# A change to a kernel

A Trainium2 kernel in raw Bass. Each change is traced through the code before it is run; then its result is given, and at the end why.

## The inputs

From the reference program:

~~~python
D_MODEL = 2048
BATCH = 1
SEQ = 256
DEPTH = 1
DIFF_HEADS = 8
DIFF_D = 64
NSA_HEADS = 8
NSA_KV = 2
NSA_GROUP = NSA_HEADS // NSA_KV
NSA_DK = 128
NSA_DV = 128
CMP_LEN = 32
CMP_STRIDE = 16
CMP_HIDDEN = 256
SLC_LEN = 64
SLC_TOPK = 16
WINDOW = 512
N_BUCKETS = 32
MAX_DISTANCE = 128
D_FF = 5632
CONV_W = 3
Q_BLOCK = 128
EPS = 1e-6
NEG = -1e30
FORCE = 1e30
TINY = 1e-30
DIFF_QK = DIFF_HEADS * 2 * DIFF_D
DIFF_V = DIFF_HEADS * 2 * DIFF_D
NSA_Q = NSA_HEADS * NSA_DK
NSA_K = NSA_KV * NSA_DK
NSA_V = NSA_KV * NSA_DV
N_GATES = NSA_HEADS * 3
SPLIT_SIZES = (DIFF_QK, DIFF_QK, DIFF_V, NSA_Q, NSA_K, NSA_V, NSA_K, NSA_V, NSA_K, NSA_V, N_GATES)
IN_COLS = 2 * DIFF_QK + DIFF_V + NSA_Q + 3 * (NSA_K + NSA_V) + N_GATES
MIX_WIDTH = DIFF_HEADS * 2 * DIFF_D + NSA_HEADS * NSA_DV
ATTN_WIDTH = D_MODEL // 2
HEAD_DIM = 64
N_Q_HEADS = ATTN_WIDTH // HEAD_DIM
N_KV_HEADS = 2
GROUP = N_Q_HEADS // N_KV_HEADS
KV_WIDTH = N_KV_HEADS * HEAD_DIM
WINDOW_2 = 128
BLOCK = 128
def setup_inputs(seed=0):
    out = dict(first_inputs(seed))
    for name, value in second_inputs(seed + 1).items():
        if name != "x":
            out[name + "_2"] = value
    return out
def setup_inputs(seed=0):
    import zlib
    import numpy as np
    out = dict(_drawn_inputs(seed))
    spreads = {}
    factors = {'lambda_q2': 8.0,
     'cmp_pos_k': 8.0,
     'conv_b': 5.884,
     'rnn_lb_logits_2': 8.0,
     'rnn_norm_gain_2': 3.908}
    for name, (base, spread) in spreads.items():
        noise = np.random.default_rng([zlib.crc32(name.encode()), seed]).standard_normal(out[name].shape)
        drawn = base * np.exp(spread * noise) if base else spread * noise
        out[name] = __import__('jax').numpy.asarray(drawn.astype(out[name].dtype))
    for name, factor in factors.items():
        out[name] = (out[name] * factor).astype(out[name].dtype)
    return out
~~~

## The kernel

This version passes the check below. Parts that the changes do not touch are left out, as marked.

~~~python
import math
import numpy as np
import concourse.bass as bass
from concourse import mybir
from contextlib import ExitStack
F32 = mybir.dt.float32
F32R = mybir.dt.float32r
ALU = mybir.AluOpType
ACT = mybir.ActivationFunctionType
AX = mybir.AxisListType
P = 128
D = 2048
S = 256
# ... lines 14 to 23 left out
CMP_LEN, CMP_STRIDE, HID = 32, 16, 256
# ... lines 25 to 49 left out
def plan():
    out, n, acc, up = {}, 0, 0, 0
    order = [("in1", "tok", 12, 8), ("cmp", "raw", 1, 16), ("out1", "tok", 4, 8),
             ("up1a", "feat", 12, FT), ("down1a", "tok", 4, 12), ("up1b", "feat", 10, FT), ("down1b", "tok", 4, 10),
             ("in2", "tok", 11, 8), ("out2", "tok", 4, 8),
             ("up2a", "feat", 8, FT), ("down2a", "tok", 4, 16), ("up2b", "feat", 8, FT), ("down2b", "tok", 4, 16)]
    for name, kind, blocks, tiles in order:
        out[name] = Gemm(kind, n, blocks, tiles, up if kind == "feat" else acc, int(name in ("up1b", "down1b", "up2b", "down2b")))
# ... lines 58 to 69 left out
def shape_constants():
    i = np.arange(P)
    c = {}
    c["ident"] = np.eye(P, dtype=np.float32)
# ... lines 74 to 109 left out
def build(nc, w, out, scratch, roots):
# ... lines 111 to 113 left out
    def ev(name):
        if name not in sems:
            sems[name] = ctx.enter_context(nc.semaphore(name))
        return sems[name]
    with ctx:
# ... lines 119 to 124 left out
        ident = sb("ident", [P, P])
        grow = sb("grow", [P, D])
        cols = sb("cols", [P, 96])
        posT = sb("posT", [P, 2, CMP_LEN])
        convT = sb("convT", [P, 4, 2 * F1 // P])
# ... lines 130 to 145 left out
        part = sb("part", [P, 2, HID], F32, mixer1)
# ... lines 147 to 152 left out
        hankel = grow[:, :].rearrange("p (h j) -> p h j", h=8)
# ... lines 154 to 159 left out
        blocks = grow[:, :].rearrange("p (v l g c) -> p v l g c", v=2, l=CMP_LEN, g=NKV)
# ... lines 161 to 201 left out
        lowsum = grow[:, 0:4 * S].rearrange("p (a s) -> p a s", a=4)
        post = grow[:, 4 * S:8 * S].rearrange("p (a s) -> p a s", a=4)
        PS = ctx.enter_context(nc.psum_tensor("PS", [P, 8, 512], F32))
# ... lines 205 to 228 left out
        WT = {"in1": (w["w_in"][0], 0), "out1": (w["w_out"][0], 0),
              "down1a": (w["w_down"][0], 0), "down1b": (w["w_down"][0], 24),
              "in2": (w["w_in_2"][0], 0), "out2": (w["w_out_2"][0], 0),
# ... lines 232 to 234 left out
        PAIRS = {"in1": 5, "out1": 2, "down1a": 2, "down1b": 0, "in2": 5, "out2": 2, "down2a": 2, "down2b": 2}
# ... lines 236 to 240 left out
        def tok_order(eng, name, tile, take, before, defer, extra, ahead, beside=None):
# ... lines 242 to 282 left out
        def _(sp):
# ... lines 284 to 286 left out
            def tok_block(name, i, b, base):
                m, k0 = WT[name]
                col, _, _, wd = place(name, i, b)
# ... lines 290 to 316 left out
            tok("out1")
# ... lines 318 to 320 left out
            tok("down1b")
            tok("in2")
            tok("out2")
# ... lines 324 to 333 left out
        def _(pool):
# ... lines 335 to 386 left out
            pool.dma_start(grow[:, :], w["post_mix_norm"][0:1, :].broadcast_to((P, D))).then_inc(ev("grow_in"), 16)
# ... lines 388 to 392 left out
            pool.dma_start(grow[:, :], w["post_ffn_norm"][0:1, :].broadcast_to((P, D))).then_inc(ev("grow_in"), 16)
            inv_sqrt(5, small[:, 4:6], small[:, 2:4], 2)
            pool.wait_ge(ev("resid"), 4 * TT)
            pool.dma_start(grow[:, :], w["mix_post_gain_2"][0:1, :].broadcast_to((P, D))).then_inc(ev("grow_in"), 16)
# ... lines 397 to 407 left out
            pool.dma_start(grow[:, :], w["mlp_post_gain_2"][0:1, :].broadcast_to((P, D))).then_inc(ev("grow_in"), 16)
# ... lines 409 to 412 left out
        NORMED = {"out1": 0, "down1b": 1, "out2": 2, "down2b": 3}
# ... lines 414 to 416 left out
        def _(act):
# ... lines 418 to 424 left out
            def tok(name, dst, before=None, defer=False, then_first=None, beside=None):
# ... lines 426 to 434 left out
                def take(i, b):
                    col, nb, bank, wd = place(name, i, b)
# ... lines 437 to 443 left out
                    if name in NORMED:
                        for t in range(TT):
                            src = yacc[:, t, span(col, wd)] if dst == "squares of sums" else PS[:, 2 * bank + t, 0:wd]
                            last = nc.scalar.activation(junk[:, 2 * bank + t, :], src, ACT.Square, accum_out=parts[:, t, span(nb, 1)])
                        last.then_inc(ev("part"), 1)
                        return
                    for t in range(TT):
                        rs = small[:, 4 + t:5 + t] if name == "in2" else 1.0
                        last = nc.scalar.activation(dst[:, t, span(col, wd)], PS[:, 4 * g.turned + 2 * bank + t, 0:wd], ACT.Copy, scale=rs)
# ... lines 453 to 457 left out
                if name not in NORMED:
# ... lines 459 to 477 left out
            def feat(name, conv, before=None, beside=None):
# ... lines 479 to 490 left out
                def first_tap(i):
# ... lines 492 to 494 left out
                    for a in range(4):
                        f = i * 2 + (2 * (g.acc if name == "up1b" else 0) + a % 2 + F1 // P * (a // 2))
                        nc.scalar.activation(post[:, a, :], pre[:, a, 2:2 + S], ACT.Identity,
                                             scale=convT[:, 2, span(f, 1)], bias=convT[:, 3, span(f, 1)])\
# ... lines 499 to 529 left out
                def tail(part):
                    if part == 0:
                        low_sums(g.blocks - 1, 1)
                    if part == 1 and conv:
                        first_tap(g.blocks - 1)
                    if part == 2:
# ... lines 536 to 541 left out
            act.dma_start(ident[:, :], w["ident"]).then_inc(ev("ident_in"), 16)
# ... lines 543 to 561 left out
            def compress(s):
                if s in (4, 8):
                    v = s // 4 - 1
                    act.wait_ge(ev("tile_used"), used(G["cmp"].first + STAGES * (v + 1)))
                    nc.scalar.activation(part[:, v, :], PS[:, 6 + v, 0:HID], ACT.Copy).then_inc(ev("part_out"), 1)
# ... lines 567 to 592 left out
            first_tiles("out1")
# ... lines 594 to 600 left out
            tok("out1", "squares", then_first="up1a")
# ... lines 602 to 605 left out
            tok("down1b", "squares of sums", before=last_up, then_first="in2")
# ... lines 607 to 667 left out
            first_tiles("out2")
# ... lines 669 to 675 left out
            tok("out2", "squares", then_first="up2a")
# ... lines 677 to 682 left out
        def _(dve):
# ... lines 684 to 689 left out
            def tok(name, add, before=None, extra=None, then_first=None, beside=None):
# ... lines 691 to 697 left out
                def take(i, b):
                    col, nb, bank, wd = place(name, i, b)
                    if add:
                        dve.wait_ge(ev("tile_used"), used((nb + 1) * g.tiles + g.first))
                        for t in range(TT):
                            last = nc.vector.tensor_tensor(yacc[:, t, span(col, wd)], PS[:, 4 * g.turned + 2 * bank + t, 0:wd],
                                                           yacc[:, t, span(col, wd)], ALU.add)
                        last.then_inc(ev("acc_free"), 1)
                    dve.wait_ge(ev("grow_in"), 16 * (NORMED[name] + 1))
                    dve.wait_ge(ev("part"), nb + (4 * NORMED[name] + 1))
                    for t in range(TT):
                        src = yacc[:, t, span(col, wd)] if add else PS[:, 2 * bank + t, 0:wd]
                        last = nc.vector.tensor_tensor(yacc[:, t, span(col, wd)], src, grow[:, span(col, wd)], ALU.mult)
                    if not add:
                        last.then_inc(ev("acc_free"), 1)
                tok_order(dve, name, tile, take if name in NORMED else None, before, False, extra,
                          None if then_first is None else lambda: first_tiles(then_first), beside)
            def feat(name, conv, before=None, beside=None):
# ... lines 716 to 732 left out
                def taps(i):
                    for tap, name_ in ((1, "tap_mid"), (0, "conv_done")):
# ... lines 735 to 738 left out
                        for a in range(4):
                            f = i * 2 + (2 * (g.acc if name == "up1b" else 0) + a % 2 + F1 // P * (a // 2))
                            last = nc.vector.scalar_tensor_tensor(post[:, a, :], pre[:, a, tap:tap + S],
                                                                  convT[:, tap, span(f, 1)], post[:, a, :],
# ... lines 743 to 779 left out
                def tail(part):
                    if part == 0:
                        join(g.blocks - 1, 1)
                    if part == 1 and conv:
                        taps(g.blocks - 1)
                    if part == 2:
# ... lines 786 to 791 left out
            def root_of_x(k, n):
# ... lines 793 to 798 left out
                for t in range(TT):
                    nc.vector.tensor_scalar(diag[:, t, :], ident[:, :], small[:, 4 + t:5 + t], None, ALU.mult)\
# ... lines 801 to 812 left out
            def residual(name, n):
                dve.wait_ge(ev("part"), 4 * NORMED[name] + 4)
# ... lines 815 to 837 left out
            nc.vector.tensor_copy(convT[:, :, :], PS[:, 6, :].rearrange("p (j f) -> p j f", j=4)[:, :, 0:88])
# ... lines 839 to 969 left out
            first_tiles("out1")
# ... lines 971 to 977 left out
            tok("out1", False, then_first="up1a")
            residual("out1", 3)
# ... lines 980 to 984 left out
            dve.wait_ge(ev("acc_free"), 2 + G["down1b"].acc)
            tok("down1b", True, before=last_up, then_first="in2")
            residual("down1b", 5)
# ... lines 988 to 1067 left out
            first_tiles("out2")
# ... lines 1069 to 1080 left out
                nc.vector.tensor_tensor(proj2[:, t, C_IR:C_IR + 1024], proj2[:, t, C_FR:C_FR + 1024],
                                        proj2[:, t, C_GR:C_GR + 1024], ALU.mult).then_inc(ev("mixed2"), 1)
            split_turned("mix2")
            tok("out2", False, then_first="up2a")
            residual("out2", 9)
            split_turned("n4")
            last_up = feat("up2a", False, beside=root_beside(5, 10))
            tok("down2a", False, before=last_up)
            last_up = feat("up2b", False, before=nothing)
            dve.wait_ge(ev("acc_free"), 2 + G["down2b"].acc)
            tok("down2b", True, before=last_up)
            residual("down2b", 11)
        @block.tensor
        def _(pe):
            def tok(name, lhs, up=None, turned=None, extra=None):
                g, pairs = G[name], PAIRS[name]
                T = g.tiles
                def one(i, b, base):
                    _, nb, bank, wd = place(name, i, b)
                    pe.wait_ge(ev("acc_free"), nb + (g.acc + 1))
                    for j in range(T):
                        if turned is not None and b == 0:
                            pe.wait_ge(ev("actlo_" + turned), max(4, TC * (j + 1)))
                        if up is not None and b == 0 and j == T - (2 if up.startswith("up2") else 1):
                            pe.wait_ge(ev("g_lo"), 1 + G[up].acc + G[up].blocks)
                        s = (b * T + j) % SPLITS
                        pe.wait_ge(ev("lo_done"), base + (j + 1 + STAGES))
                        for c in range(TC):
                            k = TC * j + c
                            h, l = whi[:, s, c * wd:(c + 1) * wd], wlo[:, s, c * wd:(c + 1) * wd]
                            for t in range(TT):
                                o = PS[:, 4 * g.turned + 2 * bank + t, 0:wd]
                                ah, al = lhs[:, k, t * P:(t + 1) * P], lhs[:, k, S + t * P:S + (t + 1) * P]
                                nc.tensor.matmul(o, ah, h, start=k == 0, stop=False)
                                nc.tensor.matmul(o, ah, l, start=False, stop=False)
                                last = nc.tensor.matmul(o, al, h, start=False, stop=k == TC * T - 1)
                        last.then_inc(ev("tile_used"), 1)
                if up is not None:
                    pe.wait_ge(ev("pre_done"), 1 + G[up].acc + G[up].blocks)
                    pe.wait_ge(ev("g_lo"), G[up].acc + G[up].blocks)
                if pairs:
                    with pe.Fori(0, pairs) as i:
                        for b in range(2):
                            one(i, b, i * (2 * T) + (g.first + b * T))
                for b in range(2 * pairs, g.blocks):
                    if extra is not None:
                        extra(b)
                    one(None, b, g.first + b * T)
            def feat(name, down=None, turned=None):
                g = G[name]
                with pe.Fori(0, g.blocks // 2) as r:
                    for s in range(2):
                        i = r * 2 + s
                        pe.wait_ge(ev("pre_done"), i + (g.acc + 1))
                        if s == 1 and down is not None:
                            pe.wait_ge(ev("acc_free"), 2 + G[down].acc + G[down].blocks)
                        for j in range(FT):
                            if turned is not None and s == 0:
                                pe.wait_ge(ev("actlo_" + turned), min(FC * (j + 1), KC))
                            pe.wait_ge(ev("lo_done"), i * FT + (g.first + j + 1 + STAGES))
                            for c in range(FC):
                                k = j % (FT // 2) * FC + c
                                for f in range(2):
                                    o = PS[:, 4 * (s ^ g.turned) + 2 * (j // (FT // 2)) + f, :]
                                    at = slice(c * FW + f * P, c * FW + (f + 1) * P)
                                    nc.tensor.matmul(o, whi[:, j % SPLITS, at], actT[:, k, :], start=k == 0, stop=False)
                                    last = nc.tensor.matmul(o[:, S:2 * S], wlo[:, j % SPLITS, at], actT[:, k, 0:S],
                                                            start=False, stop=k == KC - 1)
                            last.then_inc(ev("tile_used"), 1)
            def turn(name, ready, n):
                if ready != "resid":
                    pe.wait_ge(ev(ready), n)
                for c in range(KC):
                    if ready == "resid" and c % 8 == 0:
                        pe.wait_ge(ev("resid"), n + (c // 8 + 1) * TT)
                    for t in range(TT):
                        at = (c % 2) * S + t * P
                        if ready == "diag":
                            last = nc.tensor.matmul(PS[:, c // 2, at:at + P], src_of(name, t, c), diag[:, t, :], start=True, stop=True)
                        else:
# ... lines 1161 to 1166 stand in the diff
            pe.wait_ge(ev("ident_in"), 16)
            pe.wait_ge(ev("vecs_in"), 16 * 7)
            pe.wait_ge(ev("more_vecs_in"), 16 * 7)
            nc.tensor.transpose(PS[:, 7, 0:90], vecs[0:90, 0, :], ident[0:90, 0:90])
            nc.tensor.transpose(PS[:, 7, 128:192], vecs[0:64, 1, :], ident[0:64, 0:64])
            for j in range(4):
                last = nc.tensor.transpose(PS[:, 6, j * P:j * P + 88], vecs[0:88, 2 + j, :], ident[0:88, 0:88])
            last.then_inc(ev("vecs_mm"), 1)
            pe.wait_ge(ev("cols"), 1)
            def bias_rows(b):
                k = b - G["in1"].blocks + 2
                if k >= 0:
                    pe.wait_ge(ev("flip_in"), 16)
                    pe.wait_ge(ev("hankel_in"), 16 * (k + 1))
                    pe.wait_ge(ev("actlo_n1"), KC)
                    if k:
                        pe.wait_ge(ev("bias_done"), 4)
                    for n in range(4):
                        nc.tensor.matmul(PS[:, 4 + n, :], flip, hankel[:, 2 * n:2 * n + 2, :].rearrange("p h j -> p (h j)"),
                                         start=True, stop=True).then_inc(ev("bias_mm"), 1)
            turn("n1", "diag", 2)
            tok("in1", actT, turned="n1", extra=bias_rows)
            pe.wait_ge(ev("acc_free"), 2 + G["in1"].blocks)
            pe.wait_ge(ev("bias_done"), 8)
            COLS = ([C_DQ + c * P for c in range(8)] + [C_DK + c * P for c in range(8)] + [C_NQ + c * P for c in range(8)]
                    + [c0 + g * P for c0 in (C_KC, C_VC, C_KS, C_KW) for g in range(NKV)])
            for m, n in enumerate(TURN1):
                if m >= 8:
                    pe.wait_ge(ev("qt_d" if m % 2 else "qt_a"), (m - 8) // 2 + 1)
                for c in range(2):
                    for t in range(TT):
                        at = COLS[2 * n + c]
                        last = nc.tensor.transpose(PS[:, m % 8, c * S + t * P:c * S + (t + 1) * P],
                                                   proj[:, t, at:at + P], ident[:, :])
                last.then_inc(ev("qt_mm"), 1)
            pe.wait_ge(ev("qt_a"), 8)
            pe.wait_ge(ev("qt_d"), 8)
            def hidden():
                pe.wait_ge(ev("part_out"), 2)
                for n in range(4):
                    last = nc.tensor.matmul(PS[:, 6, n * 32:(n + 1) * 32], part[:, n // 2, n % 2 * P:(n % 2 + 1) * P], stack[:, :],
                                            start=True, stop=True)
                last.then_inc(ev("hidden_mm"), 1)
            def compress(s):
                g = G["cmp"]
                if 1 <= s <= g.tiles // 2:
                    pe.wait_ge(ev("tile_used"), used(g.first + 2 * s))
                    pe.sem_inc(ev("lo_done"), 2)
                if s < g.tiles // 2:
                    v = s // 4
                    pe.wait_ge(ev("blocks_done"), 4 * (v + 1) + 1)
                    for j in (2 * s, 2 * s + 1):
                        pe.wait_ge(ev(f"landed{j % STAGES}"), 16 * ((g.first + j) // STAGES + 1))
                        for l in range(FC):
                            k = FC * (j % STAGES) + l
                            last = nc.tensor.matmul(PS[32 * l:32 * l + 32, 6 + v, 0:HID],
                                                    blocks[:, v, k, :, :].rearrange("p g c -> p (g c)"),
                                                    stage[:, j % STAGES, l * HID:(l + 1) * HID],
                                                    start=j % STAGES == 0, stop=j % STAGES == STAGES - 1)
                        last.then_inc(ev("tile_used"), 1)
                if s == 8:
                    pe.wait_ge(ev("stack_in"), 16)
                    hidden()
                    pe.wait_ge(ev("w2_in"), 32)
                    pe.wait_ge(ev("hid_done"), 1)
                    for a in range(2):
                        nc.tensor.matmul(PS[:, 7, 0:32], w2[:, 0, a, :], hid[:, 0, a, :], start=a == 0, stop=a == 1)
                    for g in range(NKV):
                        for a in range(2):
                            last = nc.tensor.matmul(PS[0:NC, 7, (2 + g) * P:(3 + g) * P], hid[:, 1, a, g * 16:g * 16 + NC],
                                                    w2[:, 1, a, :], start=a == 0, stop=a == 1)
                    last.then_inc(ev("kc_mm"), 1)
                if s == 9:
                    pe.wait_ge(ev("kc_out"), 1)
                    for n in range(HN * TT):
                        h, t = n // TT, n % TT
                        g = h // (HN // NKV)
                        last = nc.tensor.matmul(PS[:, 7, n * 16:n * 16 + NC], QT[:, 16 + h, t * P:(t + 1) * P],
                                                kcT[:, g * 16:g * 16 + NC], start=True, stop=True)
                    last.then_inc(ev("cmp_mm"), 1)
                if s == 10:
                    pe.wait_ge(ev("cmp_probs"), 1)
            def branch(s):
                if s < HD:
                    return [(QT[64 * m:64 * m + 64, s, :], QT[64 * m:64 * m + 64, 8 + s, :]) for m in range(2)], C_DV + s * P
                h, kind = (s - HD) // 2, (s - HD) % 2
                g = h // (HN // NKV)
                return [(QT[:, 16 + h, :], QT[:, 28 + 2 * kind + g, :])], (C_VS, C_VW)[kind] + g * P
            for s in range(NBR + 3):
                if s < NBR:
                    if s >= 2:
                        pe.wait_ge(ev("max1"), s - 1)
                    for m, (q, k) in enumerate(branch(s)[0]):
                        nc.tensor.matmul(PS[:, 2 * (s % 2) + m, 0:P], q[:, 0:P], k[:, 0:P], start=True, stop=True)
                        last = nc.tensor.matmul(PS[:, 2 * (s % 2) + m, P:SK], q[:, P:S], k[:, 0:S], start=True, stop=True)
                    last.then_inc(ev("log_mm1"), 1)
                compress(s)
                if 2 <= s < NBR + 2:
                    r = s - 2
                    pe.wait_ge(ev("probs1"), r + 1)
                    if r >= 1:
                        pe.wait_ge(ev("pt_out1"), r if r <= HD else r - 1)
                    src = probs[:, r % 2, :] if r < HD else scores[:, r % 2, 0, :]
                    for b in range(3):
                        last = nc.tensor.transpose(PS[:, bank_of(4, r), b * P:(b + 1) * P], src[:, b * P:(b + 1) * P], ident[:, :])
                    if r >= HD:
                        last = nc.tensor.transpose(PS[0:NC, bank_of(4, r), SK:SK + P], pcs[:, (r - HD) // 2, (r - HD) % 2, :], ident[:, :])
                    last.then_inc(ev("pt_mm1"), 1)
                if s >= 3:
                    r = s - 3
                    pe.wait_ge(ev("pt_out1"), r + 1)
                    if r >= 1:
                        pe.wait_ge(ev("o_out1"), r if r <= HD else r - 1)
                    v = branch(r)[1]
                    pt, o = probsT[:, r % 2, :], PS[:, bank_of(5, r), :]
                    if r >= HD:
                        nc.tensor.matmul(o[:, 2 * P:3 * P], pcT[:, r % 2, :], vc[:, (r - HD) // HN, :], start=True, stop=True)
                    nc.tensor.matmul(o[:, 0:P], pt[:, 0:P], proj[:, 0, v:v + P], start=True, stop=True)
                    nc.tensor.matmul(o[:, P:2 * P], pt[:, P:2 * P], proj[:, 0, v:v + P], start=True, stop=False)
                    nc.tensor.matmul(o[:, P:2 * P], pt[:, 2 * P:3 * P], proj[:, 1, v:v + P], start=False, stop=True)\
                        .then_inc(ev("pv_mm1"), 1)
# ... lines 1288 to 1299 stand in the diff
            pe.wait_ge(ev("kdup"), 1)
            for m, n in enumerate(TURN2):
                if m >= 8:
                    pe.wait_ge(ev("qt2_d" if m % 2 else "qt2_a"), (m - 8) // 2 + 1)
                for c in range(2):
                    for t in range(TT):
                        if n == 4:
                            src = kdup[:, t, c, :, :].rearrange("p u d -> p (u d)")
                        else:
                            at = C_QA + (2 * n + c) * P if n < 4 else C_QR + (2 * n + c - 16) * P
                            src = proj2[:, t, at:at + P]
                        last = nc.tensor.transpose(PS[:, m % 8, c * S + t * P:c * S + (t + 1) * P], src, ident[:, :])
                last.then_inc(ev("qt2_mm"), 1)
            pe.wait_ge(ev("qt2_a"), 7)
            pe.wait_ge(ev("qt2_d"), 6)
            pe.wait_ge(ev("ln_done"), 1)
            pe.wait_ge(ev("f_done"), 1)
            for n in range(4):
                for k in range(4):
                    h, t = 4 * (n % 2) + k, n // 2
                    last = nc.tensor.transpose(PS[:, n, k * P:(k + 1) * P], lnf[:, h, t * P:(t + 1) * P], ident[:, :])
                last.then_inc(ev("logf_mm"), 1)
            pe.wait_ge(ev("logf_out"), 4)
            def window_scores(s):
                if s >= 1:
                    pe.wait_ge(ev("max2"), s)
                rows = slice(64 * (s % 2), 64 * (s % 2) + 64)
                q, k = QT2[rows, s // 2, :], QT2[rows, 8 + s // (HA // NKV), :]
                nc.tensor.matmul(PS[:, 6, 0:P], q[:, 0:P], k[:, 0:P], start=True, stop=True)
                nc.tensor.matmul(PS[:, 6, P:SK], q[:, P:S], k[:, 0:S], start=True, stop=True).then_inc(ev("log_mm2"), 1)
            def window_turn(r):
                pe.wait_ge(ev("exp2"), r + 1)
                if r >= 1:
                    pe.wait_ge(ev("o_out2"), r)
                for b in range(3):
                    last = nc.tensor.transpose(PS[:, 7, b * P:(b + 1) * P], scores2[:, r % 2, b * P:(b + 1) * P], ident[:, :])
                last.then_inc(ev("pt_mm2"), 1)
            def window_values(r):
                pe.wait_ge(ev("pt_out2"), r + 1)
                v = C_VA + r // (HA // NKV) * 64
                pt, o = probsT2[:, r % 2, :], PS[:, 7, SK:SK + P]
                nc.tensor.matmul(o[:, 0:64], pt[:, 0:P], proj2[:, 0, v:v + 64], start=True, stop=True)
                nc.tensor.matmul(o[:, 64:P], pt[:, P:2 * P], proj2[:, 0, v:v + 64], start=True, stop=False)
                nc.tensor.matmul(o[:, 64:P], pt[:, 2 * P:3 * P], proj2[:, 1, v:v + 64], start=False, stop=True)\
                    .then_inc(ev("pv_mm2"), 1)
            NR = HR * TT
            pe.wait_ge(ev("key_done"), 1)
            pe.wait_ge(ev("mix2_in"), 64)
            def exponents(n):
                h, t = n // TT, n % TT
                if n >= 1:
                    pe.wait_ge(ev("fac"), n)
                lf = logf[:, t, h, :]
                nc.tensor.matmul(PS[:, 0, :], lf, sums[:, 0:4, :].rearrange("p l t -> p (l t)"), start=True, stop=True)
                nc.tensor.matmul(PS[:, 1, 0:3 * P], lf, sums[:, 4:7, :].rearrange("p l t -> p (l t)"), start=True, stop=True)
                nc.tensor.matmul(PS[:, 1, 3 * P:4 * P], lf, sums[:, 7 + t, :], start=True, stop=True).then_inc(ev("exps_mm"), 1)
            exponents(0)
            for n in range(NR + 3):
                if 1 <= n <= NR:
                    r = n - 1
                    h, t = r // TT, r % TT
                    pe.wait_ge(ev("qf"), r + 1)
                    pe.wait_ge(ev("kf"), r + 1)
                    if r >= 1:
                        pe.wait_ge(ev("masked"), r)
                    if t == 1:
                        pe.wait_ge(ev("kcross_done"), h + 1)
                        if h >= 1:
                            pe.wait_ge(ev("cross_out"), h)
                        nc.tensor.matmul(PS[:, 4, 0:P], kcross[:, :], qf[:, 7, :], start=True, stop=True).then_inc(ev("cross_mm"), 1)
                    for l in range(8):
                        lhs = kf[:, l, :] if l < 7 else QT2[:, 24 + h, t * P:(t + 1) * P]
                        rhs = qf[:, l, :] if l < 7 else QT2[:, 16 + h, t * P:(t + 1) * P]
                        last = nc.tensor.matmul(PS[:, 2 + l // 4, (l % 4) * P:(l % 4 + 1) * P], lhs, rhs, start=True, stop=True)
                    last.then_inc(ev("att_mm"), 1)
                if n < HA:
                    window_scores(n)
                if n >= 3:
                    r = n - 3
                    h, t = r // TT, r % TT
                    pe.wait_ge(ev("att_out"), r + 1)
                    if r >= 1:
                        pe.wait_ge(ev("o_out"), r)
                    v = C_IR + h * P
                    if t == 0:
                        nc.tensor.matmul(PS[:, 5, 0:P], attT[:, r % 2, :], proj2[:, 0, v:v + P], start=True, stop=True).then_inc(ev("o_mm"), 1)
                    else:
                        nc.tensor.matmul(PS[:, 5, 0:P], attT[:, r % 2, :], proj2[:, 1, v:v + P], start=True, stop=False)
                        pe.wait_ge(ev("cross_out"), h + 1)
                        nc.tensor.matmul(PS[:, 5, 0:P], crossT[:, :], proj2[:, 0, v:v + P], start=False, stop=True).then_inc(ev("o_mm"), 1)
                if 2 <= n < HA + 2:
                    window_turn(n - 2)
                if n + 1 < NR:
                    exponents(n + 1)
                if 2 <= n < HA + 2:
                    window_values(n - 2)
            pe.wait_ge(ev("o_out"), NR)
# ... lines 1397 to 1402 stand in the diff
            tok("down2a", gT2, "up2a")
            feat("up2b", "down2a")
            tok("down2b", gT2, "up2b")
_INS = ["x", "pre_mix_norm", "w_in", "lambda_q1", "lambda_k1", "lambda_q2", "lambda_k2", "diff_subln", "cmp_pos_k",
        "cmp_pos_v", "cmp_k_w1", "cmp_k_w2", "cmp_v_w1", "cmp_v_w2", "rel_bias", "w_out", "post_mix_norm",
        "pre_ffn_norm", "w_up", "conv_w", "conv_b", "w_down", "post_ffn_norm", "w_in_2", "attn_sinks_2",
        "attn_out_gain_2", "rnn_lb_logits_2", "rnn_norm_gain_2", "w_out_2", "mix_pre_gain_2", "mix_post_gain_2",
        "mlp_pre_gain_2", "mlp_post_gain_2", "w_up_2", "w_down_2"]
def kernel(**inputs):
    import concourse.bacc as bacc
    from concourse.bass_utils import run_bass_kernel_spmd
    nc = bacc.Bacc("TRN2", target_bir_lowering=False, num_devices=1)
    arrays, w = {}, {}
    for name in _INS:
        a = np.ascontiguousarray(inputs[name])
        arrays[f"in_{name}"] = a
        w[name] = nc.dram_tensor(f"in_{name}", a.shape, F32, kind="ExternalInput").ap()
    for name, a in shape_constants().items():
        arrays[f"const_{name}"] = a
        w[name] = nc.dram_tensor(f"const_{name}", a.shape, F32, kind="ExternalInput").ap()
    out = nc.dram_tensor("out", (1, S, D), F32, kind="ExternalOutput").ap()
    scratch = nc.dram_tensor("bias_by_distance", (16, SK), F32, kind="Internal").ap()
    roots = nc.dram_tensor("root_rows", (TT, P), F32, kind="Internal").ap()
    build(nc, w, out, scratch, roots)
    r = run_bass_kernel_spmd(nc, [arrays], core_ids=[0])
    return r.results[0]["out"]
~~~

## The check

Each version is built for the chip and then run in the instruction-level simulator with its race detector on. The run must end, and the outputs must be finite and agree with the reference within bounds. A version can fail by a data race, a semaphore race, a deadlock, NaN or inf, wrong values, a read of memory that it has not written, or a refusal by the build. The simulator fills memory that was never written with NaN and refuses most reads of bytes that still belong to an earlier tile.

## Change 1, to the kernel above

~~~diff
--- before.py
+++ after.py
@@ -1161,6 +1161,10 @@
                             last = nc.tensor.transpose(PS[:, c // 2, at:at + P], src_of(name, t, c), ident[:, :])
                     if c % 2:
                         last.then_inc(ev("turned_" + name), 1)
+            def idle_matmuls(name, bank):
+                pe.wait_ge(ev("part"), 4 * NORMED[name] + 3)
+                for _ in range(9):
+                    nc.tensor.matmul(PS[:, bank, 0:352], ident[:, :], convT[:, :, :].rearrange("p j f -> p (j f)"), start=True, stop=True)
             pe.sem_inc(ev("tile_used"), SPLITS)
             pe.wait_ge(ev("tab_in"), 32)
             nc.tensor.matmul(PS[0:16, 5, 0:SK], tab, hot, start=True, stop=True).then_inc(ev("urow_mm"), 1)
@@ -1288,12 +1292,14 @@
             pe.wait_ge(ev("o_out1"), NBR)
             turn("mix1", "mixed1", 2)
             tok("out1", actT, turned="mix1")
+            idle_matmuls("out1", 4)
             pe.wait_ge(ev("acc_free"), 2 + G["out1"].acc + G["out1"].blocks)
             turn("n2", "resid", 0)
             feat("up1a", turned="n2")
             tok("down1a", gT1, "up1a")
             feat("up1b", "down1a")
             tok("down1b", gT1, "up1b")
+            idle_matmuls("down1b", 0)
             turn("n3", "resid", 4)
             tok("in2", actT, turned="n3")
             pe.wait_ge(ev("acc_free"), 2 + G["in2"].acc + G["in2"].blocks)
@@ -1397,6 +1403,7 @@
             pe.wait_ge(ev("ssq"), 4)
             turn("mix2", "mixed2", 4)
             tok("out2", actT, turned="mix2")
+            idle_matmuls("out2", 4)
             pe.wait_ge(ev("acc_free"), 2 + G["out2"].acc + G["out2"].blocks)
             turn("n4", "resid", 8)
             feat("up2a", turned="n4")
~~~

### Trace

1. The diff, hunk by hunk.
- Hunk 1 defines `idle_matmuls(name, bank)` on the tensor queue: a wait on `part` at `4 * NORMED[name] + 3`, then nine matmuls into `PS[:, bank, 0:352]` from `ident` and `convT`, with no increment.
- Hunk 2 calls it after `tok("out1")` with bank 4 and after `tok("down1b")` with bank 0.
- Hunk 3 calls it after `tok("out2")` with bank 4.

2. Shapes. `convT` is `[P, 4, 2 * F1 // P]`, and the copy that fills it takes `[:, :, 0:88]` of four groups, so the free size is 4*88 = 352, equal to `0:352`. That is 1408 bytes, inside one 2 KiB bank. The stationary operand is 128 by 128, and K is 128 on both sides. Both operands come from SBUF in fp32 and the output is fp32 PSUM, which TensorE may write. `NORMED` is defined in the enclosing scope before the tensor block and holds all three names.

3. Are the operands written before the read? `ident` is loaded by DMA and PE waits `ident_in` at 16. `convT` is written by `nc.vector.tensor_copy(convT[:, :, :], ...)` early on the vector queue. By `out1`, PE has waited on much later vector results, such as the `actlo_mix1` chain and `proj` turns. The printed `first_tap` and `taps` only read `convT`. Its allocation is not in the `mixer1` region as `part` is. Other engines reading it at the same time is read against read in SBUF.

4. Can the wait hang? ACT increments `part` once per block: out1 gives 1..4, down1b 5..8, out2 9..12. The new thresholds are 3, 7 and 11. PE has issued all tiles of the GEMM before the wait. For out1 the vector side waits `part` at `4 * NORMED[name] + 4` in `residual`, and PE's next turn waits `resid`. PE therefore already had to stop for something that needs `part` 4. The same holds for 8 and 12. The new wait is weaker than the old dependence, at the same point of PE's queue, so it adds no cycle. One engine increments `part` in order, so no different set of increments meets the threshold.

5. Bank 4 at out1: is anyone using it? The plan gives `turned` as 1 only for up1b, down1b, up2b and down2b. So out1 writes `2 * bank + t`, and ACT and DVE read the same expression, with pairs 0-1 and 2-3. Their late reads of block 3 stay out of bank 4. One earlier user is `turn("mix1")`, which fills `c // 2` = 0..7; a later one is ACT's `take`, whose `junk` writes reach bank 4 in blocks 0 and 2 and are covered by the wait on `part` at 3. During block b = 0, `tok` waits `actlo_mix1` at `max(4, TC * (j + 1))` through the last tile, so low parts of every chunk exist before the idle matmuls. The split's lines are left out, but a low part needs the turned value and its high part; nothing printed reads bank 4 afterwards. Before that, PE waited `o_out1` at `NBR`.

6. Bank 0 at down1b. This GEMM has `turned` 1, so its outputs are banks 4..7, read as `4 * g.turned + 2 * bank + t`. The preceding up1b puts s = 1 at `4 * (1 ^ 1)`, banks 0..3, so its last block (i = 9) sits in bank 0. Is it consumed? The entry wait `pre_done` at `1 + acc + blocks` looks one short: block i starts at `i + acc + 1` with two buffers, so the count is seeded ahead and the entry wait does not prove the last join. At b = 0, j = 9, however, PE waits `g_lo` at `1 + G[up].acc + G[up].blocks`, the gated output of the last block, which follows its join. Idle matmuls come after all four blocks. down1a's use of banks 0..3 ended at `acc_free` before s = 1 of up1b. The suspicion closes.

7. Bank 4 at out2. out2 is unturned, so banks 0..3 again. `turn("mix2")` used bank 4, and `actlo_mix2` is awaited through all tiles of b = 0. ACT and DVE then read `PS[:, 2 * bank + t]` only; ACT also writes `junk`, in bank 4 for blocks 0 and 2, which the wait on `part` at 11 covers. `root_of_x` prints only `diag` and `small` work.

8. Does the scratch output harm later results? Each idle matmul is `start=True, stop=True`, and no group is open in that bank. The Trainium skill's PSUM page says such a first matmul clears bits over its own bank and quadrants only, so the live groups' banks are untouched. Matmuls complete in program order by the TensorE page, so the following `turn` overwrites later. It rewrites columns 0..511 of each bank in two chunks of 256. Nobody reads the idle values. The nine writes follow each other on one queue, in one full-array tile.

9. Weighing. No value path changes, no semaphore count changes, and the added wait is implied by a later one. The riskiest access is bank 0 after down1b: the wait on `g_lo` at `1 + G[up].acc + G[up].blocks` closes up1b's use, and the wait on `part` at 7 closes ACT's `junk` writes. The remaining doubt is only the left-out split and residual lines. The forecast is a pass.

Verdict before the run: it passes the check (chance of passing: 94 in 100).

### Result

The version passed the check. It also gave the right result on a Trainium2 chip.

## Why change 1 passed

A near version failed with a data race:

~~~text
RaceCondition: Single-core race (core 0)
WRITE(grow) without proper synchronization with prior op READ(grow) which is PE instruction #5925, but this WRITE is only synchronized with PE instructions through #5919. The current op is SDMA packets on SWDGE queue 0 (qPoolDynamic) engines 0,1,2,3,4,5,6,7,8,9,10,11,12,13,14,15 (#27 on engine 0).
Prior Instruction I-11415 :  PE Matmult out=[dt.float32@PS_set:[[4096, 128], [1, 512]]] in=[dt.float32@grow_set:[[2048, 128], [1, 512]], dt.float32@ident_set:[[128, 128], [1, 128]]] start_tensor_calc=True stop_tensor_calc=True tile_size=(128, 128) tile_position=(0, 0) 
[cut]
~~~

From that version to this one:

~~~diff
--- before.py
+++ after.py
@@ -1163,8 +1163,7 @@
                         last.then_inc(ev("turned_" + name), 1)
             def idle_matmuls(name, bank):
-                pe.wait_ge(ev("grow_in"), 16 * (NORMED[name] + 1))
                 pe.wait_ge(ev("part"), 4 * NORMED[name] + 3)
-                for _ in range(6):
-                    nc.tensor.matmul(PS[:, bank, :], ident[:, :], grow[:, 0:512], start=True, stop=True)
+                for _ in range(9):
+                    nc.tensor.matmul(PS[:, bank, 0:352], ident[:, :], convT[:, :, :].rearrange("p j f -> p (j f)"), start=True, stop=True)
             pe.sem_inc(ev("tile_used"), SPLITS)
             pe.wait_ge(ev("tab_in"), 32)
~~~

The place where it could most easily have broken is the lifetime of the SBUF source that the idle matmuls read. They carry no `then_inc`, so another engine that overwrites the source needs some later PE increment to order it behind the reads.

The near version read `grow[:, 0:512]`. The Pool queue reloads `grow` for each norm, for example `pool.dma_start(grow[:, :], w["post_ffn_norm"]...)`. The near version's PE wait on `grow_in` proves only that the load before the read has landed and does not hold back the next load. The message says exactly this: a qPoolDynamic write of `grow` is ordered behind PE only through #5919, while PE #5925 reads `grow`. The reload at fault is not named; it is likely one of the `grow` loads that follow a norm.

This version reads `convT[:, :, :].rearrange("p j f -> p (j f)")`. Its only printed write is the early `nc.vector.tensor_copy(convT[:, :, :], ...)`; `first_tap` and `taps` only read it, and no printed line writes it after the idle matmuls. The size fits: 4*88 = 352 columns.

The rule, that an overwrite must be ordered after the last read, comes from the message. The output banks are free too: the GEMM itself stays out of bank 4 while `out1` and `out2` are unturned and out of bank 0 while `down1b` uses banks 4 to 7, and the wait on `part` at 3, 7 or 11 covers ACT's `junk` writes to that bank, the last of which is in block 2.

The trace in hindsight. The forecast was right. Step 3 decided it, with "only read `convT`", but briefly: it did not set `convT` against a buffer that is reloaded, and step 9 named bank 0 after `down1b` as the riskiest access instead. Recounts hold: 352 columns and 1408 bytes, thresholds 3, 7 and 11, block i = 9 in banks 0 to 3, and the `g_lo` wait at j = 9. Step 3 leaned on the left-out vector chain, step 5 on the unseen split and `TC`, step 6 on the unseen seeding of `pre_done` and the place of the `g_lo` increment, step 7 on the unseen root code. The pass settles those doubts for the simulator, and the chip run gave the right result.

To carry over. When matmuls without an increment are added on the tensor queue, list every later writer of their SBUF source as well as of their PSUM bank. A wait that the source has landed does not protect it from the next reload.
